# A change to a kernel

A Trainium2 kernel in raw Bass. Each change is traced through the code before it is run; then its result is given, and at the end why.

## The inputs

From the reference program:

~~~python
D_MODEL = 1024
BATCH = 1
SEQ = 512
DEPTH = 2
CHUNK = 64
N_MIXERS = 2
N_RWKV = (DEPTH + 1) // 2
N_MLSTM = DEPTH // 2
EPS = 1e-6
NEG = -1e30
RW_HEAD = 64
RW_HEADS = D_MODEL // RW_HEAD
LORA_W = 64
LORA_A = 64
LORA_G = 160
RW_SEGS = (D_MODEL, LORA_W, D_MODEL, D_MODEL, LORA_A, LORA_G)
RW_IN = sum(RW_SEGS)
GN_EPS = 64e-5
ML_HEADS = 8
ML_QK = D_MODEL // 2 // ML_HEADS
ML_V = D_MODEL // ML_HEADS
ML_QKW = 2 * ML_HEADS * ML_QK
ML_VW = ML_HEADS * ML_V
ML_IN = ML_QKW + 2 * ML_VW + 2 * ML_HEADS
CONV_W = 4
GATE_CAP = 15.0
D_FF = -(-(8 * D_MODEL) // (3 * 256)) * 256
N_RET_LAYERS = (DEPTH + 1) // 2
N_MLA_LAYERS = DEPTH // 2
ROPE_BASE = 10000.0
NORM_EPS = 1e-6
RET_HEADS = 4
RET_QK_DIM = D_MODEL // RET_HEADS
RET_V_DIM = 2 * RET_QK_DIM
RET_WIDTH = RET_HEADS * RET_V_DIM
RET_CHUNK = 128
MLA_HEADS = 16
MLA_NOPE = 128
MLA_ROPE = 64
MLA_V = 128
Q_LORA = 3 * D_MODEL // 4
KV_LORA = D_MODEL // 4
MLA_WIDTH = MLA_HEADS * MLA_V
Q_BLOCK = 128
PLE_DIM = 256
def setup_inputs(seed=0):
    out = dict(first_inputs(seed))
    for name, value in second_inputs(seed + 1).items():
        if name != "x":
            out[name + "_2"] = value
    return out
def setup_inputs(seed=0):
    import zlib
    import numpy as np
    out = dict(_drawn_inputs(seed))
    spreads = {}
    factors = {'rw_w2': 8.0,
     'rw_a0': 7.294,
     'rw_k_k': 6.302,
     'rw_k_a': 4.843,
     'rw_gn_w': 5.672,
     'rw_gn_b': 7.45,
     'ml_conv_b': 8.0,
     'ml_b_i': 23.401,
     'ml_hn_w': 4.421,
     'post_norm_g_2': 2.753,
     'ret_gn_g_2': 3.352,
     'mla_q_norm_g_2': 5.86,
     'mla_kv_norm_g_2': 3.603}
    for name, (base, spread) in spreads.items():
        noise = np.random.default_rng([zlib.crc32(name.encode()), seed]).standard_normal(out[name].shape)
        drawn = base * np.exp(spread * noise) if base else spread * noise
        out[name] = __import__('jax').numpy.asarray(drawn.astype(out[name].dtype))
    for name, factor in factors.items():
        out[name] = (out[name] * factor).astype(out[name].dtype)
    return out
~~~

## The kernel

This version passes the check below. Parts that the changes do not touch are left out, as marked.

~~~python
from contextlib import ExitStack
import numpy as np
import concourse.bass as bass
from concourse import mybir
F32 = mybir.dt.float32
F32R = mybir.dt.float32r
I32 = mybir.dt.int32
ALU = mybir.AluOpType
ACT = mybir.ActivationFunctionType
AX_X = mybir.AxisListType.X
P = 128
T = 512
D = 1024
KD = D // P
# ... lines 15 to 22 left out
HEAD = 64
ML_HEADS, ML_QK, ML_V, CONV_W, GATE_CAP = 8, 64, 128, 4, 15.0
RET_HEADS, RET_QK, RET_V = 4, 256, 512
# ... lines 26 to 60 left out
class Chip:
    def __init__(self, nc, ctx, io):
# ... lines 63 to 76 left out
        self.ones = self.keep("ones", [P, P])
        self.ident = self.keep("ident", [P, P])
# ... lines 79 to 85 left out
        self.gn_eps = self.keep("gn_eps", [P, 1])
        self.bank = [ctx.enter_context(nc.psum_tensor(f"bank{n}", [P, 512], F32)) for n in range(8)]
# ... lines 88 to 129 left out
    def keep_pair(self, name, shape):
        offset = self.top
        raw = self.keep(name, shape)
        return raw, self.keep(name + "_high", shape, F32R), self.over(name + "_low", shape, F32R, offset)
    def load(self, sp, b):
        s = b % SLOTS
        if b >= SLOTS:
            sp.wait_ge(self.gemm_done, 2 * (b - SLOTS + 1))
        sp.dma_start(self.ring[:, s, :], self.io["stream"][b]).then_inc(self.w_full[s], 16)
    def take_blocks(self, n):
        b, self.blocks = self.blocks, self.blocks + n
        return b
    def take_groups(self, n):
        u, self.groups = self.groups, self.groups + n
        return u
    def keep_warm(self, pe, n):
        for _ in range(n):
            pe.matmul(self.bank[7][:, 0:P], self.ident[:, :], self.ones[:, :], start=True, stop=True)
    def slot(self, b, kt):
        return self.ring[:, b % SLOTS, 0:(SLOT // kt) * kt].rearrange("p (k n) -> p k n", k=kt)
    def wait_block(self, pe, b, i=0):
        pe.wait_ge(self.w_full[b % SLOTS], 16 * (b // SLOTS + 1) + 16 * i)
    def wait_pair(self, pe, u, i=0):
        pe.wait_ge(self.pair_free[u % 2], 2 * (u // 2) + 4 * i)
    def pair(self, u):
        return self.bank[2 * (u % 2)], self.bank[2 * (u % 2) + 1]
    def wait_tile(self, eng, b, j, i=0):
        eng.wait_ge(self.gemm_done, 2 * b + j + 1 + 8 * i)
    def pe_features(self, pe, b0, u0, n, kt, rhs, before=None, split=None):
        cols = 2 * P
        def split_body(i, s):
            split.wait(pe, b0 + s, i)
            self.wait_pair(pe, u0 + s, i)
# ... lines 163 to 195 left out
    def pe_tokens(self, pe, b0, u0, n, kt, lhs, before=None, split=None):
        cols = 2 * P
# ... lines 198 to 228 left out
    def pe_long(self, pe, b0, u0, tiles, halves, kt, rhs, before=None, split=None):
# ... lines 230 to 265 left out
    def __init__(self, chip, b0, n, offset=None):
# ... lines 267 to 285 left out
    def wait(self, pe, b, i=0):
        pe.wait_ge(self.rest.sem, self.rest.of(self.place(b)) + 4 * i)
# ... lines 288 to 290 left out
class Norm:
    def __init__(self, chip, src, dst, tiles, gain, shift=None, bank=4, rstd=None, squares=None,
# ... lines 293 to 295 left out
        self.sq = squares or dst
        self.c, self.src, self.dst, self.tiles = chip, src, dst, tiles
        self.gain, self.shift, self.bank = gain, shift, chip.bank[bank]
# ... lines 299 to 312 left out
    def square(self, act, ready=None):
        for k in range(self.tiles):
            if ready:
                ready(k)
            act.activation(self.sq(k), self.src(k), ACT.Square).then_inc(self.squared[0], 1)
    def root_and_round(self, act, each=None):
        if not self.rooted:
            act.wait_ge(self.mean_square[0], self.mean_square[1] + 1)
            act.activation(self.rstd[:, :], self.bank[:, :], ACT.Sqrt, bias=self.c.eps[:, :],
                           scale=1.0 / (self.tiles * P)).then_inc(self.root[0], 1)
        if self.high:
            for k in range(self.tiles):
                act.wait_ge(self.scaled[0], self.scaled[1] + k + 1)
                act.activation(self.high(k), self.dst(k), ACT.Identity if self.shift else ACT.Copy,
                               **({"bias": self.shift(k)} if self.shift else {})).then_inc(self.rounded[0], 1)
                if each:
                    each(k)
        elif self.shift:
            for k in range(self.tiles):
                act.wait_ge(self.scaled[0], self.scaled[1] + k + 1)
                act.activation(self.dst(k), self.dst(k), ACT.Identity, bias=self.shift(k))\
                   .then_inc(self.normed[0], 1)
    def tensor(self, pe):
        for k in range(self.tiles):
            pe.wait_ge(self.squared[0], self.squared[1] + k + 1)
            mm = pe.matmul(self.bank[:, :], self.c.ones[:, :], self.sq(k),
# ... lines 339 to 364 left out
    def wait(self, eng, k):
        eng.wait_ge(self.normed[0], self.normed[1] + k + 1)
class Step:
    def __init__(self, chip, name, results, tally=None):
# ... lines 369 to 381 left out
        chip.entries[chip.phase] = self
class Tail:
    def __init__(self, chip, offset, u):
        self.c, self.u, self.phase = chip, u, chip.phase
        self.sq = chip.over("tail_squares", [P, 2, T], F32, offset)
        self.acc = chip.over("tail_sum", [P, T], F32, offset + 8 * T)
        self.cols = chip.over("tail_cols", [P, T // P], F32, offset + 12 * T)
# ... lines 389 to 392 left out
        chip.tail = self
    def next(self):
        return self.c.entries[self.phase + 1]
    def square(self, act, n):
# ... lines 397 to 400 left out
        act.activation(self.sq[:, n % 2, :] if n else self.acc[:, :], self.c.x[:, n, :], ACT.Square)\
# ... lines 402 to 407 left out
    def add(self, dve, n):
# ... lines 409 to 411 left out
        dve.tensor_tensor(self.acc[:, :], self.acc[:, :], self.sq[:, n % 2, :], ALU.add).then_inc(self.added.sem, 1)
    def tensor(self, pe):
        c, tok = self.c, lambda j: slice(j * P, (j + 1) * P)
        pe.wait_ge(self.added.sem, self.added.of(KD - 3))
        for j in range(T // P):
            pe.matmul(c.bank[4][:, j:j + 1], self.acc[:, tok(j)], c.ones[:, 0:1], start=(j == 0), stop=False)
        c.keep_warm(pe, 4)
        pe.wait_ge(self.squared.sem, self.squared.of(KD - 1))
        for j in range(T // P):
            mm = pe.matmul(c.bank[4][:, j:j + 1], self.sq[:, (KD - 1) % 2, tok(j)], c.ones[:, 0:1],
                           start=False, stop=(j == T // P - 1))
        mm.then_inc(self.mean.sem, 1)
        c.keep_warm(pe, 2)
        pe.wait_ge(self.inverse.sem, self.inverse.of(0))
        for j in range(T // P):
            mm = pe.matmul(c.bank[5][:, tok(j)], self.cols[:, j:j + 1].to_broadcast([P, P]), c.ident[:, :],
                           start=True, stop=True)
        mm.then_inc(self.spread.sem, 1)
        c.keep_warm(pe, 8)
    def scalar(self, act):
# ... lines 432 to 435 left out
        act.activation(self.cols[:, :], self.c.bank[4][:, 0:T // P], ACT.Sqrt, bias=self.c.eps[:, :], scale=1.0 / D)\
# ... lines 437 to 453 left out
        chip.entries[chip.phase] = self
    def parts(self, k):
        return self.high(k), self.low(k)
    def wait(self, pe, k):
        pe.wait_ge(self.rest.sem, self.rest.of(k))
class RawTail:
    def __init__(self, chip, offset, ready, scales):
# ... lines 461 to 463 left out
        self.sq = chip.over("tail_squares", [P, n, 2, T], F32, offset + 4 * n * T)
        self.squared, self.added = Step(chip, "tail_squared", n * KD), Step(chip, "tail_added", n * (KD - 2))
        self.mean = Step(chip, "tail_mean", n)
        chip.tail = self
    def next(self):
        return self.c.entries[self.phase + 1]
    def tile_scalar(self, act, n):
        nxt, S = self.next(), len(self.scales)
        self.ready(act, n)
        act.activation(nxt.high(n), self.c.x[:, n, :], ACT.Copy, scale=nxt.gain(n)).then_inc(nxt.rounded.sem, 1)
        for i, scale in enumerate(self.scales):
            if n >= 3:
                act.wait_ge(self.added.sem, self.added.of(S * (n - 3) + i))
            act.activation(self.sq[:, i, n % 2, :] if n else self.acc[:, i, :], self.c.x[:, n, :], ACT.Square,
                           scale=scale(n)).then_inc(self.squared.sem, 1)
    def tile_vector(self, dve, n):
        nxt, S = self.next(), len(self.scales)
# ... lines 481 to 484 left out
        if 0 < n < KD - 1:
            for i in range(S):
# ... lines 487 to 489 left out
                dve.tensor_tensor(self.acc[:, i, :], self.acc[:, i, :], self.sq[:, i, n % 2, :], ALU.add)\
                   .then_inc(self.added.sem, 1)
    def sums(self, pe, first):
        S = len(self.scales)
        for i in range(S):
            pe.wait_ge(self.added.sem, self.added.of(S * (KD - 3) + i))
            pe.matmul(self.c.bank[first + i][:, :], self.c.ones[:, :], self.acc[:, i, :], start=True, stop=False)
            pe.wait_ge(self.squared.sem, self.squared.of(S * (KD - 1) + i))
            pe.matmul(self.c.bank[first + i][:, :], self.c.ones[:, :], self.sq[:, i, (KD - 1) % 2, :],
# ... lines 499 to 523 left out
CHUNK = 64
# ... lines 525 to 537 left out
        chip.floor = chip.top
def head_group(n):
    return slice(32 * (n % 4), 32 * (n % 4) + 32)
def sum_heads(chip, pe, out, n, products, cols=slice(0, T)):
    a = n // 4
    return pe.matmul(out[head_group(n), cols], chip.k("head_groups")[:, 32 * a:32 * a + 32], products,
                     start=(a == 0), stop=(a == 1))
def spread_heads(chip, pe, out, n, rows):
    g, col = head_group(n), 32 * (n % 4) + 2 * (n // 4)
    for h in range(2):
        mm = pe.matmul(out[h * HEAD:(h + 1) * HEAD, :], chip.ident[g, col + h:col + h + 1].to_broadcast([32, HEAD]),
                       rows[g, :], start=True, stop=True)
    return mm
def rwkv_project(chip):
    chip.limit = SBUF
# ... lines 553 to 589 left out
    summed, scale, normed = Step(chip, "rw_summed", 8), Step(chip, "rw_scale", 4), Step(chip, "rw_normed", KD)
# ... lines 591 to 605 left out
    def tensor(pe):
# ... lines 607 to 625 left out
        for k in range(KD):
            pe.wait_ge(squared.sem, squared.of(k))
            mm = pe.matmul(chip.bank[4][:, :], chip.ones[:, :], v_mix[:, k, :], start=(k == 0), stop=(k == KD - 1))
# ... lines 629 to 654 left out
        def head_sums(bank, products, step, half, done):
            for n in range(4 * half, 4 * half + 4):
                pe.wait_ge(step.sem, step.of(n))
                mm = sum_heads(chip, pe, bank, n, products(n))
# ... lines 659 to 707 left out
    def scalar(act):
# ... lines 709 to 720 left out
        act.activation(rstd, chip.bank[4][:, :], ACT.Sqrt, bias=chip.eps[:, :], scale=1.0 / D).then_inc(root.sem, 1)
        act.wait_ge(one_less.sem, one_less.of(1))
        def norm(k):
            act.wait_ge(unit.sem, unit.of(k))
            act.wait_ge(scale.sem, scale.of(k // 2))
            act.wait_ge(shift.sem, shift.of(k // 2))
            act.activation(h(k), chip.x[:, k, :], ACT.Identity, scale=chip.mod[:, 8 + k:9 + k],
                           bias=chip.mod[:, k:k + 1]).then_inc(normed.sem, 1)
        def mix(s, k):
            act.wait_ge(normed.sem, normed.of(k))
            row = MIX_ROW[s] * KD + k
            act.activation(raw[s][:, k, :], h(k), ACT.Copy, scale=om[:, row:row + 1]).then_inc(part.sem, 1)
# ... lines 733 to 743 left out
        def square_k(n):
# ... lines 745 to 747 left out
            act.activation(squares(n), f.k[:, n, :], ACT.Square, scale=chip.v("k_k")[:, n:n + 1]).then_inc(kk_sq.sem, 1)
# ... lines 749 to 790 left out
        act.activation(rn, chip.bank[4][:, :], ACT.Sqrt).then_inc(kk_root.sem, 1)
# ... lines 792 to 802 left out
        for n in range(KD):
# ... lines 804 to 809 left out
            act.activation(sigma(n), chip.pair(u)[0][:, :], ACT.Sigmoid,
                           bias=chip.v("w0")[:, n:n + 1]).then_inc(chip.pair_free[u % 2], 1)
            act.activation(f.kb[:, n, :], chip.pair(u)[1][:, :], ACT.Sigmoid,
                           bias=chip.v("a0")[:, n:n + 1]).then_inc(chip.pair_free[u % 2], 1)
# ... lines 814 to 819 left out
        act.activation(exp_table[:, :], chip.gn_eps[:, :], ACT.Exp)
        act.wait_ge(bsum.sem, bsum.of(1))
        act.activation(f.bsum[:, :], chip.bank[4][:, :], ACT.Copy).then_inc(bcopy.sem, 1)
    def vector(dve):
# ... lines 824 to 827 left out
        def scale_pair(i):
# ... lines 829 to 834 left out
            dve.scalar_tensor_tensor(out=chip.mod[:, cols], in0=chip.mod[:, cols], scalar=1.0,
                                     in1=chip.v("ada_b")[:, cols], op0=ALU.add, op1=ALU.add).then_inc(scale.sem, 1)
# ... lines 837 to 942 left out
    def __init__(self, chip, name, per, pairs=KD):
# ... lines 944 to 946 left out
    def wait(self, eng, p, k=None):
        eng.wait_ge(self.sem, self.step.of(p * self.per + (self.per - 1 if k is None else k)))
def rwkv_chunks(chip):
# ... lines 950 to 954 left out
    chip.top = chip.x_offset
# ... lines 956 to 958 left out
    chip.top = low_top
# ... lines 960 to 978 left out
    f.sq = chip.over("sq", [P, KD, T], F32, chip.x_offset)
# ... lines 980 to 997 left out
    wu_mm, u_out, w_out = per("wu_mm", 4), per("u_out", 4), per("w_out", 4)
# ... lines 999 to 1022 left out
        return 3 * KD + t if t < 2 * KD else t
    def bank(n, w):
        return chip.bank[n][:, :].rearrange("p (q w) -> p q w", w=w)
    def systems(buf, p):
        return buf[:, p, :].rearrange("p (s n) -> p s n", n=CHUNK)
    def chunk(c):
        return slice(c * CHUNK, (c + 1) * CHUNK)
    def system(h, c):
        return 4 * h + c // 2
    def keys_of(p):
        return BK[1 if p == 1 else 0]
    def first_bank(p):
        return 0 if p == 1 else 4
# ... lines 1036 to 1048 stand in the diff
    ROWS_AT = (0, 0, 0, 1, 1, 1, 1, 2)
    LOADS_AT = (0, 0, 0, 1, 1, 0, 0, 0)
    def tensor(pe):
        def scores(p, part):
            for n in range(4):
                c = 4 * part + n
                for h in range(2):
                    mm = pe.matmul(chip.bank[first_bank(p) + 2 * part + h][:, n * P:(n + 1) * P]
                                   .rearrange("p (a t) -> p a t", a=2), keys_of(p)[rows(h), c, :], f.all[rows(h), 0:5:4, p, chunk(c)], start=True, stop=True)
                    if n == 3:
                        mm.then_inc(s_mm.sem, 1)
        def both(first, second, mm_of, steps):
            for n in range(4):
# ... lines 1062 to 1068 left out
        def keys(p):
            for c in range(NC_):
                mm = pe.transpose(chip.bank[first_bank(p) + 2 + c // 4][:, (c % 4) * P:(c % 4 + 1) * P], keys_of(p)[:, c, :],
                                  chip.ident[:, :])
                if c % 4 == 3:
                    mm.then_inc(bk_mm.sem, 1)
        def rows_and_values(p):
            rows_out_, values_out = chip.bank[first_bank(p)], chip.bank[first_bank(p) + 1]
            for n in range(4):
                mm = pe.transpose(rows_out_[:, n * P:(n + 1) * P], f.nkk[:, p, n * P:(n + 1) * P], chip.ident[:, :])
# ... lines 1079 to 1111 left out
        def results(q):
            u_out.wait(pe, q)
            w_out.wait(pe, q)
# ... lines 1115 to 1218 left out
            if p == 2:
                first_product(q)
            x_and_y(q)
            if A:
                masked.wait(pe, n)
                keys(n)
            second_x(q)
            if A:
                rows_and_values(n)
            second_y(q)
            if A:
                new_rows(n)
# ... lines 1231 to 1238 stand in the diff
        gate_part(0, 1)
        second_x(q)
        bonus_spread(0)
        second_y(q)
        gains_and_reads(o)
        rows_and_new_values(q)
        results(o)
        results(q)
        n_out.wait(pe, o)
        o_out.wait(pe, o)
        gains_and_reads(q)
        gate_part(1, 0)
# ... lines 1251 to 1255 left out
        for c in range(1, NC_):
# ... lines 1257 to 1275 left out
                for n in range(half_pairs):
                    for h in range(2):
                        p = half_pairs * g + n
                        mm = pe.matmul(bank(2 + g, CHUNK)[rows(h), n, :], S[rows(h), p, :],
                                       f.r[rows(h), p, chunk(c)], start=True, stop=True)
                mm.then_inc(os_mm.sem, 1)
            if c == 1:
                bonus_spread(1)
            if c < NC_ - 1:
                if c > 1:
                    gated.wait(pe, c - 1)
                gate_tile(c + 1)
            if c == NC_ - 2:
# ... lines 1289 to 1295 stand in the diff
        def grow(p):
            cum = systems(f.cum, p)
            if p:
                keyed.wait(act, p - 1)
                kept.wait(act, p - 1)
            act.activation(e[:, :, 1:CHUNK + 1], cum, ACT.Exp, scale=-KAPPA).then_inc(grown.sem, 1)
            act.activation(en[:, :, :], cum, ACT.Exp, scale=KAPPA).then_inc(grown.sem, 1)
            grown.wait(act, p, 0)
            act.activation(ends[:, p, :], e[:, :, CHUNK], ACT.Copy).then_inc(kept.sem, 1)
        def gate_copy(n):
            gate_mm.wait(act, n)
            wu_mm.wait(act, n)
            act.activation(f.cum[:, n, :], chip.bank[gate_at(n) + 1][:, :], ACT.Copy, scale=chip.v("gn_w")[:, n:n + 1])\
               .then_inc(gate_out.sem, 1)
        def gate_bias(n):
            bonus.wait(act, n)
            act.activation(f.v[:, n, :], f.v[:, n, :], ACT.Identity, bias=chip.v("gn_b")[:, n:n + 1])\
               .then_inc(biased.sem, 1)
        def new_values_out(o, h):
            for par in range(2):
# ... lines 1316 to 1318 left out
                act.activation(UV[o % 3][rows(par), par:NC_:2, h, :], outs[rows(par), :, 0, :], ACT.Copy)\
                   .then_inc(u_out.sem, 1)
                act.activation(W[rows(par), 4 * h:4 * h + 4, :], outs[rows(par), :, 1, :], ACT.Copy)\
                   .then_inc(w_out.sem, 1)
# ... lines 1323 to 1427 left out
        for c in range(1, NC_):
# ... lines 1429 to 1438 left out
            act.activation(f.sq[:, :, chunk(c - 1)], f.r[:, :, chunk(c - 1)], ACT.Square).then_inc(f.sq_done.sem, 1)
            if c == 5:
                act.activation(f.table[:, :], chip.gn_eps[:, :], ACT.Sqrt)
# ... lines 1442 to 1448 left out
    def vector(dve):
# ... lines 1450 to 1516 left out
        def take_rows(count):
            for t in range(rows_done[0], rows_done[0] + count):
                ada_in[t % 2].wait(dve, t // 2)
                ada_tile(chip, dve, row_slot(t), row_column(t)).then_inc(ada_sum.sem, 1)
            rows_done[0] += count
# ... lines 1522 to 1526 left out
        def mask(n, only=None):
# ... lines 1528 to 1570 left out
        take_rows(2)
# ... lines 1572 to 1585 left out
        take_rows(2)
        for p in range(3, KD):
# ... lines 1588 to 1594 left out
            add_reads(o)
            if A:
                mask(n)
            merge_x(q)
            finish_corner(p)
            merge_y(q)
            take_rows(ROWS_AT[p])
        o, q = KD - 2, KD - 1
        last_merge(o)
        take_rows(2)
        merges(q)
        take_rows(2)
        bonus_tile(0)
        last_merge(q)
        gated_tile(0)
        add_reads(o)
        take_rows(2)
        def decay_of(g, c):
            return ends[:, half_pairs * g:half_pairs * (g + 1), c:c + 1].to_broadcast([P, half_pairs, CHUNK])
        def part(buf, g):
            return buf[:, half_pairs * g:half_pairs * (g + 1), :]
        def o_low(n):
            s, part_ = (b_o + n // 4) % SLOTS, slice(n % 4 * 512, (n % 4 + 1) * 512)
            dve.wait_ge(f.o_rounded.sem, f.o_rounded.of(n // 4))
            dve.tensor_tensor(chip.ring_low[:, s, part_], chip.ring[:, s, part_],
                              chip.w_high[:, (b_o + n // 4) % 2, part_].bitcast(F32), ALU.subtract)\
               .then_inc(f.o_rest.sem, 1)
        def collect_late(c):
            for g in range(2):
                os_mm.wait(dve, 2 * c + g - 2)
                dve.tensor_tensor(f.r[:, half_pairs * g:half_pairs * (g + 1), chunk(c)],
                                  bank(2 + g, CHUNK)[:, 0:half_pairs, :],
# ... lines 1627 to 1635 left out
        for c in range(1, NC_ - 1):
# ... lines 1637 to 1657 left out
            if c == 1:
                take_rows(1)
# ... lines 1660 to 1701 left out
    def sync(sp, phase):
# ... lines 1703 to 1709 left out
        def send_rows(count):
            for t in range(loads_sent[0], loads_sent[0] + count):
                if t >= 2:
                    ada_sum.wait(sp, t - 2)
                sp.dma_start(row_slot(t), row_weights(t)).then_inc(ada_in[t % 2].sem, 16)
            loads_sent[0] += count
# ... lines 1716 to 1729 left out
        def send_inverse(p, which=(0, 1)):
            for n in which:
                solved.wait(sp, p, 18 if n == 0 else 17)
                if p:
                    inv_in[n].wait(sp, p - 1)
                elif n == 0:
                    sp.wait_ge(zeros_out.sem, zeros_out.of(31))
                for par in range(2):
                    sp.dma_start(xy_dram[par, n].rearrange("s r t -> (s r t)").rearrange("(b x) -> b x", x=1040)[:, 0:1024]
                                 .rearrange("b (i t) -> b i t", t=CHUNK)[:, :, 0:16],
                                 sub[32 * par:32 * par + 32, p % 2, n, 0:256].rearrange("s (i j) -> s i j", j=16))\
                      .then_inc(inv_out[n].sem, 16)
        def fetch_inverse(p, n):
            inv_out[n].wait(sp, p)
            if p >= 2:
                (x1_out, y1_out)[n].wait(sp, p - 2)
            for par in range(2):
                sp.dma_start(XY[p % 2][rows(par), n, :, :],
                             xy_dram[par, n, :, 0:CHUNK, :].rearrange("s r t -> r s t")).then_inc(inv_in[n].sem, 16)
        send_rows(2)
        send_lower(0)
        fetch_blocks(0)
        send_rows(2)
        send_lower(1)
        fetch_blocks(1)
        send_inverse(0)
        fetch_inverse(0, 0)
        fetch_inverse(0, 1)
        send_lower(2)
        send_inverse(1)
        fetch_blocks(2)
        fetch_inverse(1, 0)
        fetch_inverse(1, 1)
        send_lower(3)
        fetch_blocks(3)
        send_inverse(2)
        fetch_inverse(2, 0)
        fetch_inverse(2, 1)
        send_rows(2)
# ... lines 1769 to 1781 stand in the diff
                ada_sum.wait(sp, ROWS_EARLY - 1)
                chip.load(sp, b_g)
                gr_mm.wait(sp, KD - 3)
                no_mm.wait(sp, KD - 3)
                send_rows(2)
        send_rows(2)
        chip.load(sp, b_o)
        send_rows(2 * KD + 1 - loads_sent[0])
    diagonal = Step(chip, "ch_diagonal", 1)
    return tensor, scalar, vector, gpsimd, sync
def rwkv_output(chip):
    chip.limit = SBUF - 8 * SLOT
    f = chip.rwkv
    rows = chip.keep("gn_rows", [P, T])
# ... lines 1796 to 1798 left out
    z_low = chip.over("z_low", [P, KD, T], F32R, f.v_offset)
    split_last = Split(chip, b_o + 2, 2, offset=f.r_offset)
    tail = Tail(chip, f.kb_offset, u_o)
    x_back, g1_in, g1_late = Load(chip), Load(chip), Load(chip)
    g1 = chip.keep("g1_weights", [P, KD - 1, D])
    g1_sum = Step(chip, "rw_g1_sum", KD - 1)
    ada_biased, ada_one_plus = Step(chip, "ada_biased", 1), Step(chip, "ada_one_plus", 0)
    sq_done, var_mm = Step(chip, "rw_sq", 1), Step(chip, "rw_var", 2)
    root, inverse = Step(chip, "rw_root", 2), Step(chip, "rw_inverse", 2)
    with_gate = Step(chip, "rw_with_gate", KD)
    spread, unit, gated = Step(chip, "rw_spread", KD), Step(chip, "rw_unit", KD), Step(chip, "rw_gated", KD)
    z_rounded, z_rest = Step(chip, "rw_z_rounded", KD), Step(chip, "rw_z_rest", KD)
    spread_bank = (4, 5, 7, 6)
# ... lines 1812 to 1824 stand in the diff
            if n >= 4:
                pe.wait_ge(unit.sem, unit.of(n - 4))
            spread_heads(chip, pe, chip.bank[spread_bank[n % 4]][:, :], n, rows).then_inc(spread.sem, 1)
        pe.wait_ge(inverse.sem, inverse.of(1))
        for n in range(4):
            spread_tile(n)
        for s in range(2):
            pe.wait_ge(f.o_rest.sem, f.o_rest.of(4 * s + 3))
            chip.wait_pair(pe, u_o + s)
        parts = [[a[:, :].rearrange("p (k n) -> p k n", k=KD)
                  for a in (chip.w_high[:, (b_o + s) % 2, :], chip.ring_low[:, (b_o + s) % SLOTS, :])] for s in range(2)]
        for k in range(KD):
            pe.wait_ge(z_rest.sem, z_rest.of(k))
            for m in range(4):
                mm = three(pe, chip.pair(u_o + m // 2)[m % 2][:, :], parts[m // 2], k, slice(m % 2 * P, (m % 2 + 1) * P),
                           (z_high[:, k, :], z_low[:, k, :]), k == 0, k == KD - 1)
                if k == KD - 1:
                    mm.then_inc(chip.gemm_done, 1)
            if k + 4 < KD:
                spread_tile(k + 4)
        chip.pe_features(pe, b_o + 2, u_o + 2, 2, KD, lambda k: (z_high[:, k, :], z_low[:, k, :]), split=split_last)
        tail.tensor(pe)
    def scalar(act):
        last = slice(T - CHUNK, T)
        act.activation(f.sq[:, :, last], f.r[:, :, last], ACT.Square).then_inc(sq_done.sem, 1)
        act.dma_start(g1[:, 3:, :], chip.io["gains"][0, 0, 1]).then_inc(g1_in.sem, 16)
# ... lines 1851 to 1857 stand in the diff
            act.wait_ge(gated.sem, gated.of(n))
            act.activation(z_high[:, n, :], z[:, n, :], ACT.Copy).then_inc(z_rounded.sem, 1)
            if n >= 6:
                act.wait_ge(with_gate.sem, with_gate.of(KD - 1))
                split_last.high(act, b_o + n - 4)
        for n in range(4):
            tail.square(act, n)
        tail.next().split.high(act, tail.next().b0)
        for n in range(4, KD - 1):
            tail.square(act, n)
        tail.scalar(act)
    def gpsimd(pool):
        tail.gpsimd(pool)
# ... lines 1871 to 1873 left out
        for n, cols in enumerate(halves):
# ... lines 1875 to 1909 left out
    chip.floor = chip.base_floor
# ... lines 1911 to 2027 left out
        w_high, w_low, bank = self.high_place(d, i), self.place(d, i, 1), self.bank(d, name)
# ... lines 2029 to 2121 left out
def ffn(chip, layer):
# ... lines 2123 to 2168 left out
    rows = [(chip.io["gains"][layer, 1, n // 4][:, n % 4, :], m + 40 + n) for n in range(KD)]
# ... lines 2170 to 2310 left out
    def vector(dve):
        rows_done = [0]
        def take_rows(count):
            for t in range(rows_done[0], rows_done[0] + count):
                dve.wait_ge(here[t % 2].sem, here_base[t % 2] + 16 * (t // 2 + 1))
                ada_tile(chip, dve, ada_slot[:, t % 2, :], rows[t][1]).then_inc(ada_sum.sem, 1)
            rows_done[0] += count
# ... lines 2318 to 2375 left out
        for p, part in enumerate(FF_UNITS):
            b, u = downs[p]
            cols = 2 * P * FF_PARTS[p]
            for d in part:
# ... lines 2380 to 2383 left out
                if n is None:
                    take_rows(in_unit[p][0])
                    seven.join_d(dve, d, p5[:, :])
                    splits[p].low(dve, b, cols=cols)
                    take_rows(in_unit[p][1])
# ... lines 2389 to 2393 left out
                    take_rows(in_unit[p][2])
# ... lines 2395 to 2432 left out
            take_rows(in_down[p])
            evict(p, 1)
            take_rows(in_down[p])
            splits[p].low(dve, b + 2, cols=cols)
            evict(p, 2)
            take_rows(in_down[p])
            evict(p, 3)
            take_rows(in_down[p])
# ... lines 2441 to 2453 left out
    def sync(sp, phase):
        sent = [0]
        def send_rows(count):
            for t in range(sent[0], sent[0] + count):
                if t >= 2:
                    sp.wait_ge(ada_sum.sem, ada_sum.of(t - 2))
                sp.dma_start(ada_slot[:, t % 2, :], rows[t][0]).then_inc(here[t % 2].sem, 16)
            sent[0] += count
# ... lines 2462 to 2464 left out
        for p in range(len(FF_UNITS)):
# ... lines 2466 to 2468 left out
            send_rows(in_unit[p][0] + in_unit[p][1])
            chip.load(sp, b + 2)
            send_rows(in_unit[p][2])
            chip.load(sp, b + 3)
            if p + 1 < len(FF_UNITS):
                send_rows(2 * in_down[p])
                chip.load(sp, b + 4)
                send_rows(2 * in_down[p])
# ... lines 2477 to 2480 left out
def mlstm(chip):
# ... lines 2482 to 2503 left out
    cols = chip.keep("token_cols", [P, 7, ST, 1])
    rows = chip.keep("gate_rows", [40, 5, T])
# ... lines 2506 to 2511 left out
    rows = range(ADA_EARLY, 40)
# ... lines 2513 to 2534 left out
    sq, den, power, factor = Step(chip, "ml_sq", ST * H), Step(chip, "ml_den", 5 * H), Step(chip, "ml_pow", 2 * H), \
# ... lines 2536 to 2552 left out
    def tensor(pe):
# ... lines 2554 to 2557 left out
        def gate_columns():
            pe.wait_ge(gate_v.sem, gate_v.of(4))
            for n in range(ST):
                mm = pe.matmul(chip.bank[7][:, n * H:(n + 1) * H], ee[:, n * P:(n + 1) * P], chip.ident[0:H, 0:H],
                               start=True, stop=True)
            mm.then_inc(cols_mm.sem, 1)
            for n in range(ST):
                mm = pe.matmul(chip.bank[6][:, n * H:(n + 1) * H], mt[:, n * P:(n + 1) * P], chip.ident[0:H, 0:H],
                               start=True, stop=True)
            mm.then_inc(cols_mm.sem, 1)
        def broadcast(hd):
            if hd >= 2:
                pe.wait_ge(bc_ready.sem, bc_ready.of(hd - 2))
            pe.matmul(chip.bank[4 + hd % 2][:, :], chip.ident[0:H, hd:hd + 1].to_broadcast([H, P]), mm_,
# ... lines 2572 to 2601 left out
        def turn(hd):
# ... lines 2603 to 2605 left out
            for j in range(ST):
                mm = pe.transpose(turned_bank(hd)[:, j * P:(j + 1) * P], nd[:, j, 0:P], chip.ident[:, :])
# ... lines 2608 to 2678 left out
    def scalar(act):
        def silu(n):
            act.wait_ge(taps.sem, taps.of(4 * n + 3))
            act.activation(qk[:, n, :], conv[:, n % 2, :], ACT.Silu, bias=chip.v("conv_b")[:, n:n + 1])\
# ... lines 2683 to 2697 left out
        act.activation(gb[:, :], chip.v("gate_b")[0:40, :], ACT.Copy, scale=1.0 / GATE_CAP).then_inc(gate.sem, 1)
        act.wait_ge(gate.sem, gate.of(0))
        chip.wait_tile(act, b_g, 1)
        act.activation(lf, chip.pair(u_g)[0][32:32 + H, :], ACT.Tanh, bias=gb[32:32 + H, 1:2],
                       scale=1.0 / GATE_CAP).then_inc(gate.sem, 1)
        act.activation(li, chip.pair(u_g)[0][0:H, :], ACT.Tanh, bias=gb[0:H, 0:1],
                       scale=1.0 / GATE_CAP).then_inc(gate.sem, 1)
# ... lines 2705 to 2707 left out
        act.activation(lf, lf, ACT.Exp, scale=-GATE_CAP).then_inc(gate.sem, 1)
        act.wait_ge(gate.sem, gate.of(3))
        act.activation(lf, lf, ACT.Ln, bias=chip.ones[32:32 + H, 0:1]).then_inc(gate.sem, 1)
        for s in range(4):
# ... lines 2712 to 2717 left out
            if s == 2:
                act.wait_ge(cols_mm.sem, cols_mm.of(1))
                act.activation(enm[:, :, :], chip.bank[6][:, 0:ST * H].rearrange("p (a n) -> p a n", a=ST), ACT.Exp,
                               scale=-1.0).then_inc(enm_ready.sem, 1)
        def exponentials(hd):
# ... lines 2723 to 2729 left out
            for i in range(ST):
                act.activation(weight(hd, i, i), dg[:, hd % 2, i * P:(i + 1) * P], ACT.Exp,
                               bias=ecol[:, i, hd:hd + 1], scale=-1.0).then_inc(ex.sem, 1)
            for i in (0, 2, 1):
                act.activation(wts[:, hd % 2, OFF[i]:OFF[i] + (ST - 1 - i) * P], m_all[:, hd, (i + 1) * P:T], ACT.Exp,
                               bias=ecol[:, i, hd:hd + 1], scale=-1.0).then_inc(ex.sem, 1)
# ... lines 2736 to 2742 left out
        def scale(hd):
            act.wait_ge(factor.sem, factor.of(hd))
            for j in range(ST):
                act.activation(nd[:, j, 0:P], nd[:, j, 0:P], ACT.Copy, scale=cols[:, 5, j, :]).then_inc(scaled.sem, 1)
# ... lines 2747 to 2750 left out
        for hd in range(H):
# ... lines 2752 to 2757 left out
            if hd:
                scale(hd - 1)
            chip.wait_tile(act, b_o + hd // 2, hd % 2)
            u = u_o + hd // 2
            act.activation(og[:, hd, :], chip.pair(u)[hd % 2][:, :], ACT.Tanh, scale=0.5)\
# ... lines 2763 to 2767 left out
        scale(H - 1)
# ... lines 2769 to 2779 left out
    def vector(dve):
        rows_done = [0]
        def take_rows(count):
            for t in range(rows_done[0], rows_done[0] + count):
                dve.wait_ge(here[t % 2].sem, here_base[t % 2] + 16 * (t // 2 + 1))
                ada_tile(chip, dve, ada_slot[:, t % 2, :], 48 + rows[t]).then_inc(ada_sum.sem, 1)
            rows_done[0] += count
# ... lines 2787 to 2789 left out
        for n in range(KD):
# ... lines 2791 to 2803 left out
            if n % 2:
                take_rows(1)
        take_rows(3)
# ... lines 2807 to 2821 left out
        for hd in range(H):
            dve.wait_ge(bc_mm.sem, bc_mm.of(hd))
            dve.tensor_copy(m_all[:, hd, :], chip.bank[4 + hd % 2][:, :]).then_inc(bc_ready.sem, 1)
            if hd == 3:
                take_rows(6)
        take_rows(5)
# ... lines 2828 to 2835 left out
        def normalise(hd):
# ... lines 2837 to 2842 left out
            for j in range(ST):
                dve.scalar_tensor_tensor(out=squares[:, j, :], in0=nd[:, j, 0:P], scalar=1.0 / ML_V,
                                         in1=nd[:, j, 0:P], op0=ALU.mult, op1=ALU.mult,
                                         accum_out=ms[:, j, :]).then_inc(sq.sem, 1)
# ... lines 2847 to 2853 left out
            dve.wait_ge(sq.sem, sq.of(ST * hd + ST - 1))
# ... lines 2855 to 2934 left out
    def sync(sp, phase):
        for n in range(17):
# ... lines 2937 to 2939 left out
            for t in ROWS_BEHIND.get(n, ()):
# ... lines 2941 to 2948 left out
class Rope:
    def __init__(self, chip, column, tables_first=False):
        self.chip, self.column = chip, column
# ... lines 2952 to 2963 left out
    def scalar(self, act):
# ... lines 2965 to 2967 left out
        act.activation(self.turns[:, :], self.ang[:, :], ACT.Sin, scale=0.5).then_inc(s.sem, 1)
# ... lines 2969 to 2993 left out
    def wait(self, eng):
        eng.wait_ge(self.ready.sem, self.ready.of(0))
# ... lines 2996 to 2998 left out
        chip.post, self.chip, self.phase = self, chip, chip.phase
    def next(self):
        return self.chip.entries[self.phase + 1]
def retention(chip):
    ST, RH = T // P, RET_HEADS
    VT = RET_V // P
# ... lines 3005 to 3024 left out
    sq = chip.over("o_squared", [P, VT, T], F32, turn_offset)
# ... lines 3026 to 3028 left out
    before = chip.tail
# ... lines 3030 to 3035 left out
    both, roots, inverse = Step(chip, "ret_both", 1), Step(chip, "ret_in_root", 2), Step(chip, "ret_inverse", 2)
# ... lines 3037 to 3057 left out
    def tensor(pe):
# ... lines 3059 to 3092 left out
        def mean_square(hd):
            pe.wait_ge(summed.sem, summed.of((VT - 1) * hd + VT - 2))
            for t in range(ST):
                mm = pe.matmul(chip.bank[0][:, t:t + 1], sq[:, 0, tok(t)], chip.ones[:, 0:1], start=True, stop=True)
            mm.then_inc(ms_mm.sem, 1)
        def spread_rstd(hd):
            pe.wait_ge(recip.sem, recip.of(hd))
            for t in range(ST):
                mm = pe.matmul(chip.bank[1][:, tok(t)], rstd_col[:, t:t + 1].to_broadcast([P, P]), chip.ident[:, :],
# ... lines 3102 to 3107 left out
        for i in range(ST):
            mm = pe.matmul(chip.bank[6][:, i:i + 1], rho[:, tok(i)], chip.ident[:, 0:1],
# ... lines 3110 to 3153 left out
    def scalar(act):
# ... lines 3155 to 3160 left out
        act.activation(rho[:, :], rho[:, :], ACT.Sqrt, bias=chip.eps_eps[:, :], scale=1.0 / D).then_inc(roots.sem, 1)
        act.activation(first_rstd[:, :], chip.bank[4][:, :], ACT.Sqrt, bias=chip.eps[:, :], scale=1.0 / D)\
# ... lines 3163 to 3174 left out
        def round_v(hd, half):
            b, u = heads[hd]
            for j in range(2):
# ... lines 3178 to 3180 left out
                for a in range(2):
                    act.activation(v_high[:, 2 * j + a, half * 2 * P:(half + 1) * 2 * P],
                                   chip.pair(u + 2 + half)[j][:, a * 2 * P:(a + 1) * 2 * P], ACT.Copy,
                                   scale=rho_col[:, 2 * j + a:2 * j + a + 1]).then_inc(v_rounded.sem, 1)
# ... lines 3185 to 3188 left out
        def squares(hd):
            for j in range(VT):
                act.wait_ge(o_mm.sem, o_mm.of(hd * VT + j))
                act.activation(sq[:, j, :], chip.bank[4 + j][:, :], ACT.Square).then_inc(sq_done.sem, 1)
        def root_of(hd):
            act.wait_ge(ms_mm.sem, ms_mm.of(hd))
            act.activation(rstd_col[:, :], chip.bank[0][:, 0:ST], ACT.Sqrt, bias=chip.eps[:, :],
                           scale=1.0 / RET_V).then_inc(root.sem, 1)
# ... lines 3197 to 3233 left out
    def vector(dve):
# ... lines 3235 to 3314 left out
        def add_squares(hd):
            for j in range(1, VT):
# ... lines 3317 to 3319 left out
                dve.tensor_tensor(sq[:, 0, :], sq[:, 0, :], sq[:, j, :], ALU.add).then_inc(summed.sem, 1)
# ... lines 3321 to 3361 left out
class PleEntry:
    def __init__(self, chip, layer, base, split, b_p, u_p, b_g, x_high, x_low, pp):
# ... lines 3364 to 3367 left out
        self.sq = chip.over("y_squares", [P, 2, T], F32, base + 8 * T)
# ... lines 3369 to 3378 left out
        chip.entries[chip.phase] = self
        split.prefetched = split.swapped = True
    def tensor(self, pe):
        chip = self.c
# ... lines 3383 to 3385 left out
        for n in range(KD):
# ... lines 3387 to 3393 left out
            if n == 0:
                pe.wait_ge(self.added.sem, self.added.of(KD - 3))
                pe.matmul(chip.bank[4][:, :], chip.ones[:, :], self.acc[:, :], start=True, stop=False)
                pe.wait_ge(self.squared.sem, self.squared.of(KD - 1))
                pe.matmul(chip.bank[4][:, :], chip.ones[:, :], self.sq[:, (KD - 1) % 2, :], start=False, stop=True)\
# ... lines 3399 to 3401 left out
    def scalar(self, act):
        chip, a = self.c, self.a
        act.dma_start(self.p_in[:, :, :], chip.io["p"][self.layer].rearrange("(k p) t -> p k t", p=P))\
           .then_inc(self.loaded.sem, 16)
        for n in range(KD):
# ... lines 3407 to 3410 left out
            act.activation(self.a.y[:, n, :], chip.pair(u)[n % 2][:, :], ACT.Copy,
                           scale=chip.v("post_g")[:, self.layer * KD + n:self.layer * KD + n + 1])\
# ... lines 3413 to 3415 left out
            act.activation(self.sq[:, n % 2, :] if n else self.acc[:, :], chip.pair(u)[n % 2][:, :], ACT.Square)\
# ... lines 3417 to 3427 left out
        act.activation(self.rstd[:, :], chip.bank[4][:, :], ACT.Sqrt, bias=chip.eps[:, :], scale=1.0 / D)\
# ... lines 3429 to 3442 left out
    def vector(self, dve):
        x, y = self.c.x, self.a.y
        for n in range(1, KD - 1):
# ... lines 3446 to 3448 left out
            dve.tensor_tensor(self.acc[:, :], self.acc[:, :], self.sq[:, n % 2, :], ALU.add).then_inc(self.added.sem, 1)
# ... lines 3450 to 3469 left out
    def wait(self, pe, k):
        pe.wait_ge(self.rest.sem, self.rest.of(k))
# ... lines 3472 to 3476 left out
    chip.top = chip.base_floor + 4 * 6 * KD * T
# ... lines 3478 to 3487 left out
        tail, chip.out_ready = None, added
# ... lines 3489 to 3525 left out
def mla(chip):
# ... lines 3527 to 3553 left out
    chip.top = chip.base_floor + 7 * 4 * KD * T
# ... lines 3555 to 3564 left out
    before = chip.tail
# ... lines 3566 to 3605 left out
    def tensor(pe):
# ... lines 3607 to 3610 left out
        chip.pe_features(pe, b_r, u_r, 1, KD, h_parts, split=split)
        chip.pe_features(pe, b_g, u_g, 4, KD, h_parts, split=split)
# ... lines 3613 to 3617 left out
        for qt in range(4):
# ... lines 3619 to 3654 left out
            def values(hd):
                for i in range(ST):
# ... lines 3657 to 3659 left out
                    for j in range(i, ST):
                        if i == 0:
                            pe.wait_ge(soft.sem, soft.of(hd * ST + j))
                        mm = pe.transpose(chip.bank[i % 2][:, tok(j)], pr[:, row(j, i, i + 1)], chip.ident[:, :])
# ... lines 3664 to 3701 left out
    def scalar(act):
        rope.load(act)
        act.wait_ge(before.mean.sem, before.mean.of(0))
        act.activation(rho[:, :], chip.bank[4][:, :], ACT.Sqrt, bias=chip.eps[:, :], scale=1.0 / D)\
# ... lines 3706 to 3729 left out
        for qt in range(4):
# ... lines 3731 to 3735 left out
            for n in range(4):
                g = u + 1 + n // 2
                chip.wait_tile(act, b + 1 + n // 2, n % 2)
                act.activation(qn_high[:, n, :], chip.pair(g)[n % 2][:, :], ACT.Copy, scale=SCALE)\
# ... lines 3740 to 3762 left out
            for a in range(4):
                hd = 4 * qt + a
                for j in range(ST):
# ... lines 3766 to 3770 left out
                    act.activation(pr[:, row(j)], chip.bank[4 + j][:, 0:w], ACT.Exp,
                                   bias=small[:, 0, 4 * (hd % 4) + j:4 * (hd % 4) + j + 1],
# ... lines 3773 to 3941 left out
def block_trunk(nc, io, phases):
    with ExitStack() as ctx:
        chip = Chip(nc, ctx, io)
# ... lines 3945 to 3988 left out
        def _(dve):
            for pair in chip.pair_free:
                dve.sem_inc(pair, 2)
            dve.memset(chip.ones[:, :], 1.0).then_inc(const_ready, 1)
            dve.memset(chip.eps[:, :], EPS).then_inc(const_ready, 1)
            dve.memset(chip.gn_eps[:, :], GN_EPS).then_inc(const_ready, 1)
# ... lines 3995 to 4000 left out
        def _(pool):
            pool.memset(chip.ident[:, :], 0.0).then_inc(const_ready, 1)
            pool.wait_ge(const_ready, CONSTS - 1)
            pool.affine_select(out=chip.ident[:, :], in_=chip.ident[:, :], compare_op=ALU.not_equal, fill=1.0,
# ... lines 4005 to 4019 left out
def rwkv_weights(i, s):
    o = {"r": 0, "w": D, "k": D + 64, "v": 2 * D + 64, "a": 3 * D + 64, "g": 3 * D + 128}[s]
    return i["rw_w_in"][0][:, o:o + {"w": LORA, "a": LORA, "g": LORA_G}.get(s, D)]
# ... lines 4023 to 4043 left out
    both = weight_blocks(w[:, :2 * P], KD, P), weight_blocks(w[:, FF:FF + 2 * P], KD, P)
# ... lines 4045 to 4106 left out
def constants():
# ... lines 4108 to 4111 left out
    made = {
        "centring": (p == q) - same / np.float32(HEAD),
# ... lines 4114 to 4167 left out
~~~

## The check

Each version is built for the chip and then run in the instruction-level simulator with its race detector on. The run must end, and the outputs must be finite and agree with the reference within bounds. A version can fail by a data race, a semaphore race, a deadlock, NaN or inf, wrong values, a read of memory that it has not written, or a refusal by the build. The simulator fills memory that was never written with NaN and refuses most reads of bytes that still belong to an earlier tile.

## Change 1, to the kernel above

~~~diff
--- before.py
+++ after.py
@@ -1036,13 +1036,13 @@
     def rows_bank(p):
         return (5, 7, 1)[min(p, 2)]
     def outer_at(p):
-        return (2, 3, 6, 7) if p == KD - 1 else (4, 5, 6, 7)
+        return (2, 3, 4, 5) if p == KD - 1 else (4, 5, 6, 7)
     def new_at(p):
-        return {KD - 2: 4, KD - 1: 2}.get(p, 0)
+        return {KD - 2: 6, KD - 1: 2}.get(p, 0)
     def gains_at(p):
-        return {KD - 2: 0, KD - 1: 4}.get(p, 2)
+        return {KD - 2: 0, KD - 1: 6}.get(p, 2)
     def gate_at(n):
-        return 4 if n and n % 2 == 0 else 6
+        return 6 if n and n % 2 == 0 else 4
     def scores_of(p, par):
         return SC[p % 3][rows(par), :, par:NC_:2, :].rearrange("p h c n -> p (h c) n")
     ROWS_EARLY = 8
@@ -1231,8 +1231,8 @@
         o, q = KD - 2, KD - 1
         rows_and_new_values(o)
         first_product(q)
-        u_out.wait(pe, o)
-        w_out.wait(pe, o)
+        u_out.wait(pe, o, 1)
+        w_out.wait(pe, o, 1)
         chip.wait_block(pe, b_g)
         gate_part(0, 0)
         x_and_y(q)
@@ -1289,7 +1289,7 @@
                 gated.wait(pe, 6)
                 f.sq_done.wait(pe, 3)
                 for n in range(6):
-                    sum_heads(chip, pe, chip.bank[4], n, f.sq[:, n, 0:T // 2], slice(0, T // 2))
+                    sum_heads(chip, pe, chip.bank[6], n, f.sq[:, n, 0:T // 2], slice(0, T // 2))
         pe.sem_inc(chip.gemm_done, 2)
     def scalar(act):
         act.wait_ge(first.sem, first.of(0))
@@ -1769,13 +1769,13 @@
         for p in range(3, KD):
             if p + 1 < KD:
                 send_lower(p + 1)
-            send_inverse(p, (0,))
-            if p + 1 < KD:
+                send_inverse(p, (0,))
                 fetch_blocks(p + 1)
-            fetch_inverse(p, 0)
-            if p == KD - 1:
-                send_rows(2)
-            send_inverse(p, (1,))
+                fetch_inverse(p, 0)
+                send_inverse(p, (1,))
+            else:
+                send_inverse(p)
+                fetch_inverse(p, 0)
             fetch_inverse(p, 1)
             send_rows(LOADS_AT[p])
             if p == KD - 2:
@@ -1812,13 +1812,13 @@
     halves = (slice(0, T // 2), slice(T // 2, T))
     def tensor(pe):
         for n in range(6, KD):
-            mm = sum_heads(chip, pe, chip.bank[4], n, f.sq[:, n, 0:T // 2], slice(0, T // 2))
+            mm = sum_heads(chip, pe, chip.bank[6], n, f.sq[:, n, 0:T // 2], slice(0, T // 2))
         mm.then_inc(var_mm.sem, 1)
         for n in range(KD):
-            sum_heads(chip, pe, chip.bank[5], n, f.sq[:, n, T // 2:T - CHUNK], slice(T // 2, T - CHUNK))
+            sum_heads(chip, pe, chip.bank[7], n, f.sq[:, n, T // 2:T - CHUNK], slice(T // 2, T - CHUNK))
         pe.wait_ge(sq_done.sem, sq_done.of(0))
         for n in range(KD):
-            mm = sum_heads(chip, pe, chip.bank[5], n, f.sq[:, n, T - CHUNK:T], slice(T - CHUNK, T))
+            mm = sum_heads(chip, pe, chip.bank[7], n, f.sq[:, n, T - CHUNK:T], slice(T - CHUNK, T))
         mm.then_inc(var_mm.sem, 1)
         chip.keep_warm(pe, 12)
         def spread_tile(n):
@@ -1851,7 +1851,7 @@
         act.dma_start(g1[:, 0:3, :], chip.io["gains"][0, 0, 0, :, 1:4, :]).then_inc(g1_late.sem, 16)
         for n, cols in enumerate(halves):
             act.wait_ge(var_mm.sem, var_mm.of(n))
-            act.activation(rows[:, cols], chip.bank[4 + n][:, cols], ACT.Sqrt, bias=chip.gn_eps[:, :], scale=1.0 / HEAD)\
+            act.activation(rows[:, cols], chip.bank[6 + n][:, cols], ACT.Sqrt, bias=chip.gn_eps[:, :], scale=1.0 / HEAD)\
                .then_inc(root.sem, 1)
         act.dma_start(chip.x[:, :, :], chip.io["x"].rearrange("(k p) t -> p k t", p=P)).then_inc(x_back.sem, 16)
         for n in range(KD):
~~~

### Trace

1. Hunks in order.
- Hunk 1 swaps PSUM banks 4,5 with 6,7 in four helpers: `outer_at(7)` (2,3,6,7)→(2,3,4,5); `new_at(6)` 4→6; `gains_at(7)` 4→6; `gate_at` even n>0 4→6, otherwise 6→4. `outer_at(p<7)`, `first_bank` and `rows_bank` are untouched.
- Hunk 2: before `gate_part(0, 0)` PE waits for `u_out`/`w_out` result 1 of o=6 instead of result 3.
- Hunk 3: the early `sum_heads` moves from bank 4 to bank 6.
- Hunk 4: the SP order for p=7 changes, and one `send_rows(2)` is removed. This touches `ada_in`, `ada_sum`, `inv_out` and `inv_in`.
- Hunk 5: the `rwkv_output` sums move 4→6 and 5→7; `keep_warm(pe, 12)` follows.
- Hunk 6: the Sqrt reads `bank[6 + n]`.

2. Hunk 4, row counts on SP. Before the loop three `send_rows(2)` give `loads_sent` = 6. `LOADS_AT[3..7]` = 1,1,0,0,0, so the count is 7 after p=3 and 8 after p=4.
At p=6 the block waits `ada_sum` row `ROWS_EARLY - 1` = 7, then sends t=8,9, giving 10. The old p=7 sent t=10,11; the new one sends nothing. After the loop `send_rows(2)` sends t=10,11, then `chip.load(sp, b_o)` runs, and `send_rows(2 * KD + 1 - loads_sent[0])` sends t=12..16. The total stays 17.

3. Row counts on DVE: 2+2 before the loop, `ROWS_AT[3..7]` = 1,1,1,1,2 gives 10, then 2,2,2 gives 16, and `take_rows(1)` at c=1 gives 17. Both sides agree.
Can the later send deadlock? Sending t=10,11 needs `ada_sum` 8,9, which DVE takes at the end of p=7. DVE takes 10,11 after `last_merge(o)`.
SP's printed waits before that send are `solved.wait(sp, 7, 18/17)`, `inv_in` 6, `inv_out` 7 and `x1_out`/`y1_out` 5. None names a row past 9. The old code also placed `send_inverse(7,(0,))`, with `solved` 18, ahead of these rows.
Send t=12 waits `ada_sum` 10, which is met once DVE has taken t=10. No cycle appears in the printed lines.

4. `send_inverse(7)` runs n=0 then n=1. Each waits `inv_in[n].wait(sp, 6)` before overwriting `xy_dram[par, n]`. Each `fetch_inverse(7, n)` begins with `inv_out[n].wait(sp, p)`, so the DRAM write lands before its read. For p<7 the sequence equals the old one. `chip.load(sp, b_o)` now follows fewer sends, and `gr_mm.wait(sp, KD - 3)` and `no_mm.wait(sp, KD - 3)` at p=6 still stand ahead of it.

5. Hunk 2. `wait` computes `p * per + k`, with per=4: index 6·4+1 = 25 instead of 27. `new_values_out(o, h)` increments each semaphore once per `par`, so results 0,1 belong to the first call and 2,3 to the second.
`gate_part(0, ·)` now uses `gate_at(0)` + 1 = 5, so bank 5. The values of o that `u_out`/`w_out` signal sit at `outer_at(6)` = (4,5,6,7), the last two in banks 6,7. The gate write therefore likely no longer needs results 2,3 finished.
What the second call reads and what `x_and_y(q)` writes are in lines left out. `results(o)` still opens with the full `u_out.wait(pe, q)` and `w_out.wait(pe, q)` for its argument 6. That precedes `gains_and_reads(q)`, which writes `gains_at(7)` = 6; since `results(o)` itself writes from `new_at(6)` = 6, the reuse of bank 6 also rests on the printed `n_out.wait(pe, o)` and `o_out.wait(pe, o)` before it.

6. Hunk 1, earlier users. Banks 4,5 last held `outer_at(6)` outputs. The body of `gate_part` and the waits inside `rows_and_new_values` and `gains_and_reads` are left out, as are the readers of `outer_at(7)`. The printed `gate_copy` reads through `gate_at(n) + 1` and follows the swap. These places are undecided by the printed lines.

7. Hunk 3. At c = NC_−2 = 6, `gate_tile(7)` runs first with `gate_at(7)` = 4. Bank 6 was last used by gate tile 6, since `gate_at(6)` = 6. `gated.wait(pe, 6)` precedes the sums. This mirrors the old pairing of bank 4 with tile 6, and that wait closes it.
Accumulation: n=0..3 write quadrants 0..3 with `start=True`, and n=4,5 add. In `rwkv_output`, n=6,7 add into the same bank 6, columns 0:256. No printed matmul starts in bank 6 in between.

8. Hunk 5, bank 7. n=0..7 write columns 256:448. After `sq_done`, n=0..7 write columns 448:512.
The second `start` clears written-bits but not data, as the Trainium skill, "PSUM — Partial Sum Buffer", states, and the first group is already complete. The last matmul increments `var_mm` to result 1.
Bank 7 earlier held `gate_at(6) + 1`, which `gate_copy(6)` reads. It is presumably upstream of `gated` 6, but those lines are left out.

9. The neighbour on PE. Directly after `mm.then_inc(var_mm.sem, 1)` comes `chip.keep_warm(pe, 12)`: twelve `pe.matmul(self.bank[7][:, 0:P], ident, ones, start=True, stop=True)`, all 128 partitions, with no wait.
On ACT, for n=1: `act.wait_ge(var_mm.sem, var_mm.of(1))`, then Sqrt of `chip.bank[7][:, 256:512]`, also all partitions.
Does anything order that read against the twelve writes? ACT waits only for the matmul before them, and the warm-up matmuls increment nothing. PE's next wait, `inverse.of(1)`, comes after them. So the read and the writes are released by the same event, with no order between them.

10. Do the disjoint columns (0:128 against 256:512) help? The same PSUM page states that two engines on one bank × quadrant collide whether or not the columns overlap, and that guarding must go by bank, not by address. All four quadrants of bank 7 are shared.
Before the change the reads were on banks 4 and 5 and bank 7 took only the filler, so this conflict is new. The n=0 read of bank 6 overlaps PE writes to bank 7 only, which is a different bank.

11. Later use. `spread_bank` = (4,5,7,6) is written after `pe.wait_ge(inverse.sem, inverse.of(1))`. That wait already guarded banks 4,5 as the successor of both roots; the DVE lines are left out. Operand shapes, dtypes and space do not change, so no build refusal arises from them.

12. Weighing. The unordered PE write and ACT read of bank 7 in `rwkv_output` exist on every schedule and are fully printed. The filler leaves columns 256:512 intact, so wrong values are not the expected sign. The undecided places of steps 5 and 6 come earlier but would most likely also show as races. No deadlock was found. The forecast is a PSUM bank conflict between `keep_warm` and the Sqrt of `bank[7]`; a pass would need the detector to track bytes only.

Verdict before the run: it fails with a data race (chance of passing: 14 in 100).

### Result

The version failed with a data race.

~~~text
PsumBankConflict: PSUM bank conflict (core 0): Activation READ(bank7) and the earlier PE WRITE(bank7) both use PSUM bank 7, partitions 0-31, and nothing orders them: the earlier instruction is PE instruction #2545 and engine Activation is only synchronized with PE instructions through #2536.
Prior Instruction I-3910 :  PE Matmult out=[dt.float32@bank7_set:[[512, 128], [1, 128]]] in=[dt.float32@ones_4_52_set:[[128, 128], [1, 128]], dt.float32@ident_5_53_set:[[128, 128], [1, 128]]] start_tensor_calc=True stop_tensor_calc=True tile_size=(128, 128) tile_position=(0, 0) 
Current Instruction I-16849 : ACT Activation wait:S[step11]>=14 out=[dt.float32@gn_rows_64_112_set+256:[[512, 128], [1, 256]]] in=[dt.float32@bank7_set+256:[[512, 128], [1, 256]], dt.float32@gn_eps_13_61_set:[[1, 128], [1, 1]], 0.015625, 0] func=ActivationFunctionType.Sqrt  update:S[step12]++1
~~~

## Trying a fix

Step 9 found this: PE #2545 is one of the `keep_warm(pe, 12)` writes to `bank7` columns 0:128; ACT's Sqrt reads columns 256:512, synchronized only through #2536. The filler must leave bank 7; bank 5 takes the role that hunk 1's swap gives it.

~~~diff
--- before.py
+++ after.py
@@ -143,7 +143,7 @@
         u, self.groups = self.groups, self.groups + n
         return u
-    def keep_warm(self, pe, n):
+    def keep_warm(self, pe, n, bank=7):
         for _ in range(n):
-            pe.matmul(self.bank[7][:, 0:P], self.ident[:, :], self.ones[:, :], start=True, stop=True)
+            pe.matmul(self.bank[bank][:, 0:P], self.ident[:, :], self.ones[:, :], start=True, stop=True)
     def slot(self, b, kt):
         return self.ring[:, b % SLOTS, 0:(SLOT // kt) * kt].rearrange("p (k n) -> p k n", k=kt)
@@ -1821,5 +1821,5 @@
             mm = sum_heads(chip, pe, chip.bank[7], n, f.sq[:, n, T - CHUNK:T], slice(T - CHUNK, T))
         mm.then_inc(var_mm.sem, 1)
-        chip.keep_warm(pe, 12)
+        chip.keep_warm(pe, 12, bank=5)
         def spread_tile(n):
             if n >= 4:
~~~

The two Sqrt reads use banks 6 and 7, and the filler writes bank 5. Bank 5 last held gate tile 7; `gate_copy(7)` reads it on ACT, likely before the square that PE awaits through `sq_done`, as for bank 7 before the swap. Later spread matmuls follow on PE. A left-out reader of bank 5, or a hidden later fault, is the remaining risk; a pass is likely. Chance of passing: 84 in 100.

The patched version passed the check.

The pass confirms that bank 5 is free for the filler there under the check; the patched version was not run on a chip. The patch cures the fault: the filler and the Sqrt of `bank[7]` no longer share a bank. It adds no wait and keeps every hunk of the change. That `gate_copy(7)` comes before the square rests, as the forecast says, on left-out lines. No hunk was tested alone.

## Why change 1 failed

The deciding rule comes from the Trainium skill, "PSUM — Partial Sum Buffer": two engines must be kept apart per bank × quadrant, even at disjoint columns. The same `keep_warm(pe, 12)` call stands in the original kernel, where the Sqrt read banks 4 and 5 while the filler wrote bank 7, so the banks differed and no wait was needed.

A chip would be harmed when the two overlap: that page reports error 1004 and mostly wrong data for the colliding reader (not run).

The trace in hindsight. Steps 9 and 10 decided it and hold: the unguarded `keep_warm` writes after the `var_mm` increment, judged by bank × quadrant, are the pair that the message names. Steps 5, 6, 7, 8 and 11 rested partly on left-out lines; step 7 took `gated.wait(pe, 6)` to cover every reader of bank 6, though the body that signals `gated` is left out; step 8 guessed that `gate_copy(6)` is upstream of `gated` 6. The trace named no second fault, and none showed. The patched version keeps the swapped bank helpers, the `u_out.wait(pe, o, 1)` and `w_out.wait(pe, o, 1)` waits and the new SP order, so those doubts close for that version, in the simulator only.

To carry over. When a change moves a result to another PSUM bank, check every access to that bank by another engine that nothing orders against the read. Here that means every PE write issued between the producer's increment and the next PE wait that depends on the read, including helpers such as `keep_warm` with a fixed bank. Compare by bank and quadrant, not by column.
